# A change to a kernel

A Trainium2 kernel in raw Bass. Each change is traced through the code before it is run; then its result is given, and at the end why.

## The inputs

From the reference program:

~~~python
D_MODEL = 1024
BATCH = 1
SEQ = 512
DEPTH = 1
MEM_LEN = 256
FOX_HEADS = 8
FOX_HEAD_DIM = 64
DSA_HEADS = 8
DSA_HEAD_DIM = 64
IDX_HEADS = 8
IDX_DIM = 64
MEM_HEADS = 4
MEM_HEAD_DIM = 128
BRANCH_WIDTH = 512
N_BRANCHES = 3
D_FF = 2816
ROPE_THETA = 10000.0
Q_BLOCK = 128
TOPK_MAX = 256
EPS = 1e-6
SPLIT_SIZES = (
    BRANCH_WIDTH, BRANCH_WIDTH, BRANCH_WIDTH,
    FOX_HEADS,
    BRANCH_WIDTH, DSA_HEAD_DIM, DSA_HEAD_DIM,
    IDX_HEADS * IDX_DIM, IDX_DIM, IDX_HEADS,
    BRANCH_WIDTH,
    N_BRANCHES * D_MODEL,
)
SPLIT_POINTS = tuple(int(v) for v in np.cumsum(SPLIT_SIZES)[:-1])
D_IN = int(sum(SPLIT_SIZES))
D_MIX = D_MODEL
C_CONV = D_MIX // 2
C_POOL = D_MIX - C_CONV
CONV_HEADS = 8
CONV_WIDTH = 31
POOL_WINDOWS = (2, 4, 8, 16)
N_POOL_GROUPS = len(POOL_WINDOWS)
POOL_GROUP = C_POOL // N_POOL_GROUPS
D_IN_2 = 2 * C_CONV + C_POOL
D_FF_2 = ((8 * D_MODEL // 3 + 255) // 256) * 256
RMS_EPS = 1e-6
LN_EPS = 1e-5
_drawn_inputs = setup_inputs
def setup_inputs(seed=0):
    out = dict(first_inputs(seed))
    for name, value in second_inputs(seed + 1).items():
        if name != "x":
            out[name + "_2"] = value
    return out
def setup_inputs(seed=0):
    import zlib
    import numpy as np
    out = dict(_drawn_inputs(seed))
    spreads = {}
    factors = {'ffn1_norm': 4.72,
     'mix_norm': 4.511,
     'mem_norm': 8.0,
     'fox_q_norm': 8.0,
     'fox_k_norm': 8.0,
     'dsa_q_norm': 8.0,
     'dsa_k_norm': 8.0,
     'mem_q_norm': 8.0,
     'mem_k_norm': 8.0,
     'ffn2_norm': 6.614,
     'b_in_2': 38.186,
     'b_dw_2': 20.163,
     'ln_g_2': 84.683,
     'ln_b_2': 200.0,
     'g_mix_2': 8.0,
     's_pool_2': 8.0,
     'g_ffn_2': 8.0}
    for name, (base, spread) in spreads.items():
        noise = np.random.default_rng([zlib.crc32(name.encode()), seed]).standard_normal(out[name].shape)
        drawn = base * np.exp(spread * noise) if base else spread * noise
        out[name] = __import__('jax').numpy.asarray(drawn.astype(out[name].dtype))
    for name, factor in factors.items():
        out[name] = (out[name] * factor).astype(out[name].dtype)
    return out
~~~

## The kernel

This version passes the check below. Parts that the changes do not touch are left out, as marked.

~~~python
from contextlib import ExitStack
import numpy as np
import concourse.bass as bass
from concourse import mybir
ALU = mybir.AluOpType
ACT = mybir.ActivationFunctionType
F32 = mybir.dt.float32
F32R = mybir.dt.float32r
BF16 = mybir.dt.bfloat16
I32 = mybir.dt.int32
P = 128
D = 1024
S = 512
MEM = 256
# ... lines 15 to 18 left out
HD = 64
MHEADS = 4
FF = 2816
FC = FF // P
QB = S // P
# ... lines 24 to 35 left out
RING = 4
# ... lines 37 to 40 left out
DVE_LOWS = 4
WARM = 7
# ... lines 43 to 48 stand in the diff
U_IN = U_DN1 + N_DN
U_BR = U_IN + N_IN
U_WO = U_BR + N_BR
U_GU2 = U_WO + N_WO
U_DN2 = U_GU2 + N_GU
U_IN2 = U_DN2 + N_DN
U_WO2 = U_IN2 + N_IN2
U_GU3 = U_WO2 + N_WO2
U_DN3 = U_GU3 + N_GU
UNITS = U_DN3 + N_DN
# ... lines 59 to 72 left out
WINDOW_OF = (3, 2, 1, 0)
# ... lines 74 to 82 left out
PAIRS, IDX_PAIRS = len(ITEMS) // 2, N_IDX // 2
TURN_LAG, WEIGH_LAG = 1, 2
# ... lines 85 to 102 left out
def build(nc, T):
    ctx = ExitStack()
    with ctx:
        base = [16512]
        def at(name, shape, dt, offset=None):
            size = int(np.prod(shape[1:])) * 4
            if offset is None:
                offset = base[0]
                base[0] += size + (-size) % 32
            return nc.alloc_sbuf_tensor_at(name, shape, dt, offset=offset)
        raw_at = base[0]
        raw = at("raw_weights", [P, RING, DK * P], F32)
        wl = at("weights_low", [P, RING, DK * P], F32R, raw_at)
        wh = at("weights_high", [P, RING, DK * P], F32R)
        h = at("residual", [P, DK, S], F32)
        x_at = base[0]
        xh = at("input_high", [P, DK, S], F32R)
# ... lines 120 to 128 stand in the diff
        fk = at("fox_k", [P, 4, S], F32, big + 9 * K2)
        iq = at("idx_q", [P, 4, S], F32, big + 13 * K2)
# ... lines 131 to 135 left out
        tri = at("triangle", [P, S], F32, big + 26 * K2 + 1024)
# ... lines 137 to 151 left out
        wpool = at("pool_weights", [P, 4, P], F32, big + 28 * K2)
# ... lines 153 to 160 left out
        rstd = at("token_factor", [P, S], F32)
# ... lines 162 to 173 left out
        stat = at("softmax_stats", [P, 3, 4], F32)
# ... lines 175 to 180 stand in the diff
        def v(name, c=0):
            o = VEC_COLS[name][0] + c
            return vec[:, o:o + 1]
# ... lines 184 to 189 left out
        mem_in = at("mem_in", [P, DK, MEM], F32, big + 29 * K2)
# ... lines 191 to 201 left out
        bank = [ctx.enter_context(nc.psum_tensor(f"bank{i}", [P, S], F32)) for i in range(8)]
        sems = {}
        def sem(name):
            if name not in sems:
                sems[name] = ctx.enter_context(nc.semaphore(name))
            return sems[name]
        raw_loaded = [sem(f"raw_loaded{i}") for i in range(RING)]
        high_done, low_done, unit_done = sem("high_done"), sem("low_done"), sem("unit_done")
# ... lines 210 to 254 left out
        for c in range(8, 12):
            end = max(p for p in range(IDX_PAIRS, PAIRS) if chunk_id(2 * p) == c) + WEIGH_LAG
# ... lines 257 to 261 left out
        FINAL_ADDS = 1
# ... lines 263 to 268 stand in the diff
            return [g for g in range(GATES) if GATE_STEP[g] + 1 == n]
# ... lines 270 to 327 left out
        def _(pool):
            def low_part(u, i=None):
                pool.wait_ge(high_done, u + 1 if i is None else i * RING + (u + 1))
                pool.tensor_tensor(wl[:, u % RING, :], raw[:, u % RING, :], wh[:, u % RING, :].bitcast(F32),
                                   ALU.subtract).then_inc(low_done, 1)
            def low_parts(first, end):
                start, stop = -(-first // RING), end // RING
                for u in range(first, start * RING):
                    low_part(u)
                with pool.Fori(start, stop) as i:
                    for s in range(RING):
                        low_part(s, i)
                for u in range(stop * RING, end):
                    low_part(u)
            added_up = [0]
            def add_square(total, square):
                pool.tensor_tensor(total, total, square, ALU.add).then_inc(sem("squares_added"), 1)
                added_up[0] += 1
                pool.wait_ge(sem("squares_added"), added_up[0])
            def add_squares(name):
# ... lines 348 to 357 stand in the diff
                low_part(U_IN + j)
# ... lines 359 to 363 left out
                if IN_STEPS[i] in NORM:
                    k, n = upto_step(IN_STEPS, NORM, i), tokens(IN_STEPS[i])
                    pool.wait_ge(sem("in_square_high"), k)
                    pool.tensor_tensor(sq_low[k % 2][:, 0:n], sq_in[k % 2][:, 0:n], sq_high[k % 2][:, 0:n].bitcast(F32),
                                       ALU.subtract).then_inc(sem("in_square_low"), 1)
            for g in range(GATES):
                low_part(gate_unit(g) + 2)
                if g == GATES - 1:
                    pool.wait_ge(sem("out_split"), 12)
                    low_part(U_BR + 2)
                pool.wait_ge(sem("gates_out"), g + 1)
# ... lines 375 to 381 stand in the diff
                pool.tensor_tensor(tiles[8][:, :], first, conv[:, c, :], ALU.add).then_inc(sem("conv_totalled"), 1)
# ... lines 383 to 387 left out
            low_part(U_IN2 + 11)
            pool.wait_ge(sem("conv_done"), 2)
# ... lines 390 to 396 stand in the diff
                pool.wait_ge(sem("out_gained"), m + 1)
                pool.tensor_tensor(out_t[:, m, :], out_t[:, m, :], rstd[:, :], ALU.mult).then_inc(sem("pool_out_ready"), 1)
        @block.tensor
        def _(pe):
# ... lines 401 to 405 left out
            def project(u, out, rh, rl, low_at, n=S, inside=None, behind=None, low=low_done):
                pe.wait_ge(low, low_at)
                for k in range(DK):
                    mm = products(out, u, k, rh[:, k, 0:n], rl[:, k, 0:n], k == 0, k == DK - 1)
                    if k == DK - 1:
                        mm.then_inc(unit_done, 1)
                    if k == behind:
                        inside()
            def spread_unit(u, rh, rl, low_at, first=(), held=(None,)):
                pe.wait_ge(low_done, low_at)
                for m in first or range(DK):
                    if first and m == held[0]:
                        pe.wait_ge(sem(held[1]), held[2])
                    mm = products(bank[m][:, :], u, m, rh, rl, bool(first), False)
                mm.then_inc(unit_done, 1)
            def spread_last(name, u, first, second):
                pe.wait_ge(low_done, u + 2)
                for m in range(DK):
                    mm = products(bank[m][:, :], u, m, *first, False, False)
                    if m == DK - 1:
                        mm.then_inc(unit_done, 1)
                    mm = products(bank[m][:, :], u + 1, m, *second, False, True)
                    mm.then_inc(sem(f"{name}_gathered") if m < DK - 1 else unit_done, 1)
# ... lines 429 to 463 left out
            def gate_up(name, feed, u0):
                pair_start(feed, u0, bank[0][:, :], bank[1][:, :])
                if feed == "ffn1":
                    project(u0 + 2, bank[2][:, :], xh, xl, len(FIRST) + 1, inside=lambda: sums(feed), behind=DK - 1,
                            low=sem("first_low"))
                    project(u0 + 3, bank[3][:, :], xh, xl, len(FIRST) + 2, inside=lambda: spread_factor(feed), behind=2,
                            low=sem("first_low"))
# ... lines 471 to 496 stand in the diff
# ... lines 497 to 543 left out
                        pe.wait_ge(sem("triangle_loaded"), 16)
# ... lines 545 to 560 left out
            pe.wait_ge(sem("zeroed"), 1)
# ... lines 562 to 568 stand in the diff
                    if g < 2:
                        pe.wait_ge(sem("in_taken"), len(IN_STEPS) - 2 * (g == 0))
                    for k in range(DK):
                        for part in range(3):
                            if k == 0 and part == 0:
                                pe.wait_ge(low_done, u + 1)
# ... lines 575 to 705 left out
            for f in range(N_WO - 2):
                pe.wait_ge(sem("merged_low"), f + 1)
                spread_unit(U_WO + f, mgh[:, f, :], mgl[:, f, :], U_WO + f + 1,
                            first=(6, 7, 0, 1, 2, 3, 4, 5) if f == 0 else (), held=(3, "branches_read", DK))
# ... lines 710 to 716 stand in the diff
                if c == 1:
# ... lines 718 to 731 left out
                    pe.wait_ge(sem("pool_weights_loaded"), 16)
# ... lines 733 to 786 left out
            for c in range(2):
                pe.wait_ge(sem("mixed_low"), 4 + c + 1)
                spread_unit(U_WO2 + 4 + c, wo2_high[:, c, :], wo2_low[:, c, :], U_WO2 + 4 + c + 1)
# ... lines 790 to 796 stand in the diff
                    mm = pe.matmul(bank[4][:, b:b + 1], square[:, b * P:(b + 1) * P], ones[:, 0:1],
                                   start=(first and b == 0), stop=(last and b == QB - 1), skip_group_check=True)
# ... lines 799 to 805 stand in the diff
            last_sums(tiles[0], True, False)
# ... lines 807 to 809 left out
            last_sums(tiles[DK - 1], False, True).then_inc(sem("norm_sum"), 1)
# ... lines 811 to 818 left out
        def _(act):
            def high(u, i=None):
                wait, trip = (lambda c: c) if i is None else (lambda c: i * 4 + c), u // RING + 1
                act.wait_ge(raw_loaded[u % RING], 16 * trip if i is None else i * 16 + 16 * trip)
                if u >= RING or i is not None:
                    act.wait_ge(unit_done, wait(u - RING + 1))
                act.copy(wh[:, u % RING, :], raw[:, u % RING, :]).then_inc(high_done, 1)
            def after(u, i=None):
                if u + LEAD < UNITS:
                    high(u + LEAD, i=i)
# ... lines 829 to 836 left out
            def feed_root(name, src, n=QB, count=D, bias=0):
                act.wait_ge(sem("norm_sum"), nth(name))
                act.activation(root[:, 0, 0:n], src[:, 0:n], ACT.Sqrt, bias=eps[:, bias:bias + 1], scale=1.0 / count
                               ).then_inc(sem("norm_root"), 1)
# ... lines 841 to 852 left out
            def stepped():
                n_steps = len(IN_STEPS)
                for j in range(n_steps + FLUSH):
# ... lines 856 to 889 left out
                        act.wait_ge(sem("mem_loaded"), 16)
# ... lines 891 to 899 left out
                    if 0 <= i < n_steps and IN_STEPS[i] in ROPE:
# ... lines 901 to 907 left out
                        for to in range(0, HD if kind in ("dk", "ik") else P, half):
                            of = to + (half if to % HD == 0 else -half)
# ... lines 910 to 914 left out
                    for t, step in ((ki, 0), (kd, IN_STEPS.index("dk"))):
                        if j == step + 4:
# ... lines 917 to 942 stand in the diff
                act.activation(sin[:, :], ang[:, :], ACT.Sin).then_inc(sem("sine"), 1)
# ... lines 944 to 959 stand in the diff
# ... lines 960 to 962 left out
            for m in range(DK):
                if m in FIRST_AT:
                    part = FIRST_AT.index(m)
                    u, cols = FIRST[part]
                    act.wait_ge(raw_loaded[u] if part >= 3 else sem(f"first_raw{part}"), 16)
                    act.copy(wh[:, u, cols], raw[:, u, cols]).then_inc(high_done if part >= 3 else sem("first_high"), 1)
# ... lines 969 to 975 left out
            for m in range(DK):
                if m == 5:
                    high(3)
                feed_square(m)
# ... lines 980 to 986 stand in the diff
            def bias(hd):
# ... lines 988 to 1056 left out
            for u in range(U_BR, U_BR + N_BR):
                if u >= U_BR + 2:
                    after(u)
                for m in range(DK):
                    if U_BR + (12 * m + 11) // DK == u:
                        act.wait_ge(sem("merge_summed"), m + 1)
                        act.copy(mgh[:, m, :], tiles[3 + m % 2][:, :]).then_inc(sem("merged_high"), 1)
                        if m + 2 < DK:
                            sigmoids(m + 2)
            for u in range(U_WO, U_GU2 - 1):
# ... lines 1067 to 1073 stand in the diff
                for b in range(STACK // 2, STACK):
# ... lines 1075 to 1088 left out
                act.copy(wo2_high[:, 4 + g, :], ymix_pool[:, g, :]).then_inc(sem("mixed_high"), 1)
# ... lines 1090 to 1122 left out
            for c in range(4):
                act.wait_ge(sem("ln_scaled"), c + 1)
                act.activation(ymix[:, c, :], ymix[:, c, :], ACT.Silu, bias=v("ln_b_2", c)).then_inc(sem("ln_out"), 1)
                act.wait_ge(sem("ln_out"), c + 1)
                act.copy(wo2_high[:, c, :], ymix[:, c, :]).then_inc(sem("mixed_high"), 1)
                if c in (0, 2):
                    after(U_WO2 + 2 + c // 2)
            for u in range(U_WO2 + 4, U_GU3 - 1):
# ... lines 1131 to 1137 stand in the diff
                act.wait_ge(sem("residual_added"), added("final", m))
# ... lines 1139 to 1144 left out
            act.copy(rstd[:, :], bank[6][:, :]).then_inc(sem("out_factor"), 1)
        @block.vector
        def _(dve):
            owned = [0]
            def own(ins):
                owned[0] += 1
                ins.then_inc(sem("dve_own"), 1)
                dve.wait_ge(sem("dve_own"), owned[0])
            def low(name, gain, m):
# ... lines 1154 to 1188 left out
            def feed(name, gain, gathered, u_last, share, parts=True, count=DK):
                for m in range(count):
                    if m < DK - 1:
                        dve.wait_ge(sem(f"{gathered}_gathered"), m + 1)
                    else:
                        dve.wait_ge(unit_done, u_last + 1)
# ... lines 1195 to 1197 left out
                    if parts and m:
# ... lines 1199 to 1225 stand in the diff
                    if j - MEM_STEP == 12:
                        inverse("mem", MEM // P)
                    if j < n_steps:
# ... lines 1229 to 1234 left out
                        dve.wait_ge(unit_done, U_IN + j + 1)
# ... lines 1236 to 1239 left out
                    if 0 <= i < n_steps and IN_STEPS[i] in TURN:
# ... lines 1241 to 1249 left out
                        else:
                            for b in range(QB):
                                ins = dve.tensor_tensor(forget[:, 0, b, :], src[:, b, 0:HEADS],
# ... lines 1253 to 1312 left out
            for m in range(DK):
                if m in FIRST_AT:
                    part = FIRST_AT.index(m)
                    if part >= 3:
                        dve.wait_ge(high_done, part - 2)
# ... lines 1318 to 1322 left out
                low("ffn1", "ffn1_norm", m)
# ... lines 1324 to 1330 stand in the diff
            for name, scale in (("fox_q_norm", HD ** -0.5), ("dsa_q_norm", HD ** -0.5), ("mem_q_norm", P ** -0.5)):
                own(dve.tensor_scalar(v(name), v(name), scale, None, ALU.mult))
# ... lines 1333 to 1337 left out
            for part in TURN_PARTS:
                own(dve.scalar_tensor_tensor(out=ang[:, :], in0=turns[:, :], scalar=-part, in1=ang[:, :],
                                             op0=ALU.mult, op1=ALU.add))
# ... lines 1341 to 1346 stand in the diff
            feed("mix", "mix_norm", "g1", U_IN - 1, 0.5)
# ... lines 1348 to 1360 left out
            def shift(n):
                kind, hd, q, ext = ITEMS[n]
                s, c = n - N_IDX, n % 4
                if kind == "fox":
                    add = fbias[hd % 4][:, 0:ext]
# ... lines 1366 to 1413 left out
            for m in range(DK):
# ... lines 1415 to 1419 left out
                for n in range(3):
                    ins = dve.tensor_tensor(tiles[n][:, :], bank[3 * (m % 2) + n][:, :], gate_slot(n * DK + m),
# ... lines 1422 to 1428 left out
                                  ).then_inc(sem("merge_summed"), 1)
# ... lines 1430 to 1436 stand in the diff
                own(dve.tensor_tensor(ident_stack[:, :], ident_stack[:, :], ident[:, s * BLOCK:(s + 1) * BLOCK], ALU.add))
# ... lines 1438 to 1469 left out
            def taps():
                for c, count in DVE_TAPS.items():
                    for k in range(count):
# ... lines 1473 to 1475 left out
                        else:
                            ins = dve.scalar_tensor_tensor(out=conv[:, c, :] if k == count - 1 else total, in0=src,
# ... lines 1478 to 1489 left out
                dve.wait_ge(sem("mixed_high"), i + 1)
# ... lines 1491 to 1541 left out
            for c in range(4):
                dve.wait_ge(sem("mixed_high"), 4 + c + 1)
                dve.tensor_tensor(wo2_low[:, c, :], ymix[:, c, :], wo2_high[:, c, :].bitcast(F32), ALU.subtract
# ... lines 1545 to 1551 stand in the diff
                                         in1=h[:, DK - 1, :], op0=ALU.mult, op1=ALU.add
# ... lines 1553 to 1565 left out
def column_units(w):
    n = w.shape[1] // P
    return w.reshape(DK, P, n, P).transpose(2, 1, 0, 3).reshape(n, P, DK * P)
# ... lines 1569 to 1575 stand in the diff
    pools = np.stack([b[k, m] for k, m in POOL_HALF]).reshape(4, DK, P, P).transpose(0, 2, 1, 3)
# ... lines 1577 to 1589 left out
def pair_units(w):
    u = column_units(w)
    order = [x for c in range(4) for x in (c, 4 + c)] + [8 + g for g in WINDOW_OF]
# ... lines 1593 to 1626 left out
    tri = np.ones((P, S), np.float32)
# ... lines 1628 to 1659 left out
~~~

## The check

Each version is built for the chip and then run in the instruction-level simulator with its race detector on. The run must end, and the outputs must be finite and agree with the reference within bounds. A version can fail by a data race, a semaphore race, a deadlock, NaN or inf, wrong values, a read of memory that it has not written, or a refusal by the build. The simulator fills memory that was never written with NaN and refuses most reads of bytes that still belong to an earlier tile.

## Change 1, to the kernel above

~~~diff
--- before.py
+++ after.py
@@ -43,6 +43,10 @@
 IN_STEPS = (["ik"] + ["fq"] * 4 + ["fk"] * 4 + ["iq", "mq", "iq", "dq"] + ["fv", "km", "vm", "dq"] * 3
             + ["fv", "km", "vm", "dk", "mq", "iq", "mq", "mq", "iq"])
 GATES = 3 * DK
+PLAIN = 4
+MIXED = FC - PLAIN
+HALF = S // 2
+D_OF, E_OF, F_OF, G_OF, B21, B22, B11, B12 = range(8)
 N_GU, N_DN, N_IN, N_BR, N_WO, N_IN2, N_WO2 = 2 * FC, FC, len(IN_STEPS) + GATES, 12, 8, 12, 8
 U_GU1 = 0
 U_DN1 = U_GU1 + N_GU
@@ -120,9 +124,18 @@
         xl = at("input_low", [P, DK, S], F32R)
         big = base[0]
         base[0] += 2 * FC * S * 4
-        hh = at("hidden_high", [P, FC, S], F32R, big)
-        hl = at("hidden_low", [P, FC, S], F32R, big + FC * S * 4)
         K2 = S * 4
+        hid_a = at("hidden_first", [P, 12, S], F32, x_at + 4 * K2)
+        hid_b = at("hidden_rest", [P, FC - 12, S], F32, big + 12 * K2)
+        hl_a = at("hidden_low_first", [P, 12, S], F32R, x_at + 4 * K2)
+        hl_b = at("hidden_low_rest", [P, FC - 12, S], F32R, big + 12 * K2)
+        hh_a = at("hidden_high_first", [P, 4, S], F32R, x_at)
+        hh_b = at("hidden_high_mid", [P, 14, S], F32R, big + 22 * K2)
+        hh_c = at("hidden_high_end", [P, 4, S], F32R, big + 39 * K2)
+        xmix = [at(f"input_mixed{k}", [P, 7, S], F32R, big + o * K2) for k, o in enumerate((0, 22, 29, 36))]
+        sums = [at(f"weight_sum{e}", [P, S], F32, big + (7 + e) * K2) for e in range(3)]
+        sum_l = [at(f"weight_sum_low{e}", [P, S], F32R, big + (7 + e) * K2) for e in range(3)]
+        sum_h = [at(f"weight_sum_high{e}", [P, S], F32R, big + o * K2) for e, o in enumerate((10, 11, 43))]
         fq = at("fox_q", [P, 4, S], F32, big)
         kd = at("dsa_k", [P, S], F32, big + 4 * K2)
         fv = at("fox_v", [P, QB, BW], F32, big + 5 * K2)
@@ -175,6 +188,8 @@
         root = at("token_root", [P, 2, QB], F32)
         t_at = base[0]
         tiles = [at(f"tile{i}", [P, S], F32) for i in range(9)]
+        xsum = [at("input_sums0", [P, 8, HALF], F32, big + 12 * K2), at("input_sums1", [P, 8, HALF], F32, t_at + 4 * K2)]
+        work = at("pair_work", [P, 2, 4, HALF], F32, t_at + 2 * K2)
         ident_h = at("identity_half", [P, P], BF16)
         mask_h = at("causal_mask_half", [P, P], BF16, big + 28 * K2 + 1536)
         assert base[0] <= 229368, base[0]
@@ -263,6 +278,17 @@
         MEM_STEP = 0
         SEARCH0 = HEADS // 2
         FORGET_STEP = 9
+        GAIN = {"ffn1": "ffn1_norm", "ffn2": "ffn2_norm", "ffn3": "g_ffn_2"}
+        def hidden(f):
+            return hid_a[:, f, :] if f < 12 else hid_b[:, f - 12, :]
+        def hidden_low(f):
+            return hl_a[:, f, :] if f < 12 else hl_b[:, f - 12, :]
+        def hidden_high(f):
+            return hh_a[:, f, :] if f < 4 else hh_b[:, f - 4, :] if f < 18 else hh_c[:, f - 18, :]
+        def before(name, count):
+            return ("g1", "g2", "g3").index(name) * count
+        def halves_of(tile):
+            return tile.rearrange("p (a n) -> p a n", n=HALF)
         def gate_unit(g):
             return U_IN + len(IN_STEPS) + g
         def gates_at(n):
@@ -348,10 +374,32 @@
                 for m in range(1, POOL_SQUARES):
                     pool.wait_ge(sem("input_square"), fed(name, m))
                     add_square(tiles[0][:, :], tiles[m][:, :])
+            def mixed_input_low(name, k):
+                pool.wait_ge(sem("mixed_high"), before(name, 4) + k + 1)
+                pool.tensor_tensor(xmix[k][:, :, HALF:], xsum[k % 2][:, 0:7, :], xmix[k][:, :, 0:HALF].bitcast(F32),
+                                   ALU.subtract).then_inc(sem("mixed_low_first"), 1)
+            def gate_up_lows(name, first, u0):
+                for u in range(first, u0 + 2 * PLAIN):
+                    low_part(u)
+                    if u in (u0 + 4, u0 + 5):
+                        mixed_input_low(name, u - u0 - 4)
+                with pool.Fori(0, MIXED // 2) as i:
+                    for c in range(2):
+                        u = u0 + 2 * (PLAIN + c)
+                        for e in range(2):
+                            pool.wait_ge(sem("sum_high"), before(name, 54) + i * 6 + (3 * c + e + 1))
+                            pool.wait_ge(sem("sums"), before(name, 72) + i * 8 + (4 * c + 2 * e + 2))
+                            pool.tensor_tensor(sum_l[e][:, :], sums[e][:, :], sum_h[e][:, :].bitcast(F32), ALU.subtract
+                                               ).then_inc(sem("sum_low"), 1)
+                        pool.wait_ge(high_done, i * 4 + (u + 2))
+                        for s in (u % RING, (u + 1) % RING):
+                            pool.tensor_tensor(wl[:, s, :], raw[:, s, :], wh[:, s, :].bitcast(F32), ALU.subtract
+                                               ).then_inc(low_done, 1)
             pool.wait_ge(sem("first_low"), len(FIRST) + DVE_LOWS - 2)
             pool.sem_inc(low_done, DVE_LOWS)
             pool.wait_ge(sem("squares_totalled"), DK - 1)
-            low_parts(DVE_LOWS, U_IN + 2)
+            gate_up_lows("g1", DVE_LOWS, U_GU1)
+            low_parts(U_DN1, U_IN + 2)
             add_squares("mix")
             pool.wait_ge(sem("squares_totalled"), totalled("mix"))
             for j in range(2, len(IN_STEPS) + 2):
@@ -375,7 +423,8 @@
                 pool.tensor_tensor(gate_slot(g), gate_slot(g), rstd[:, :], ALU.mult).then_inc(sem("gates_scaled"), 1)
             low_parts(U_BR + 3, U_GU2 + 2)
             add_squares("ffn2")
-            low_parts(U_GU2 + 2, U_IN2 + 2)
+            gate_up_lows("g2", U_GU2 + 2, U_GU2)
+            low_parts(U_DN2, U_IN2 + 2)
             add_squares("mix2")
             low_parts(U_IN2 + 2, U_IN2 + 11)
             def conv_total(first, c):
@@ -390,7 +439,8 @@
             conv_total(tiles[8][:, :], 3)
             low_parts(U_IN2 + 12, U_GU3 + 2)
             add_squares("ffn3")
-            low_parts(U_GU3 + 2, UNITS)
+            gate_up_lows("g3", U_GU3 + 2, U_GU3)
+            low_parts(U_DN3, UNITS)
             add_squares("final")
             pool.wait_ge(sem("out_factor"), 1)
             for m in range(POOL_OUT):
@@ -471,26 +521,55 @@
                 else:
                     project(u0 + 2, bank[2][:, :], xh, xl, u0 + 3, inside=lambda: spread_factor(feed), behind=1)
                     project(u0 + 3, bank[3][:, :], xh, xl, u0 + 4)
-                with pe.Fori(1, FC // 2) as i:
+                for c in range(2, PLAIN):
+                    pe.wait_ge(sem("ff_banks"), before(name, FC) + c - 1)
+                    for g in range(2):
+                        u = u0 + 2 * c + g
+                        project(u, bank[2 * (c % 2) + g][:, :], xh, xl, u + 1)
+                pe.wait_ge(sem("mixed_low_first"), before(name, 2) + 2)
+                pe.wait_ge(sem("mixed_low_last"), before(name, 2) + 2)
+                with pe.Fori(0, MIXED // 2) as i:
                     for c in range(2):
-                        pe.wait_ge(sem(f"{name}_banks"), i * 2 + (c - 1))
-                        for g in range(2):
-                            project(u0 + 2 * c + g, bank[2 * c + g][:, :], xh, xl, i * 4 + (u0 + 2 * c + g + 1))
-            def down(name, feed, u0):
-                pe.wait_ge(sem(f"{feed}_factor"), 1)
-                pe.wait_ge(sem(f"{name}_split"), 3)
-                for f in range(2):
-                    spread_unit(u0 + f, hh[:, f, :], hl[:, f, :], u0 + f + 1, first=(4, 5, 6, 7, 0, 1, 2, 3) if f == 0 else (), held=(0, f"{name}_banks", FC))
-                pe.wait_ge(sem(f"{name}_split"), FC)
-                with pe.Fori(0, (FC - 6) // 4) as i:
+                        pe.wait_ge(sem("ff_banks"), before(name, FC) + i * 2 + (c + PLAIN - 1))
+                        mixed_pair(name, i, c, u0 + 2 * (PLAIN + c))
+            def mixed_product(out, high, low, of):
+                for k in range(4):
+                    w = slice(k * P, (k + 1) * P)
+                    pe.matmul(out, high[:, w], xmix[k][:, of, 0:HALF], start=k == 0, stop=False)
+                    pe.matmul(out, low[:, w], xmix[k][:, of, 0:HALF], start=False, stop=False)
+                    mm = pe.matmul(out, high[:, w], xmix[k][:, of, HALF:], start=False, stop=k == 3)
+                return mm
+            def mixed_pair(name, i, c, u):
+                gate, up, b = u % RING, (u + 1) % RING, 4 - 4 * c
+                first, second = slice(0, HALF), slice(HALF, S)
+                pe.wait_ge(sem("sum_low"), before(name, 36) + i * 4 + (2 * c + 1))
+                mixed_product(bank[b + 1][:, first], sum_h[0], sum_l[0], G_OF).then_inc(sem("sums_read"), 1)
+                pe.wait_ge(sem("sum_low"), before(name, 36) + i * 4 + (2 * c + 2))
+                mixed_product(bank[b][:, second], sum_h[1], sum_l[1], E_OF).then_inc(sem("sums_read"), 1)
+                pe.wait_ge(sem("last_sum_low"), before(name, 18) + i * 2 + (c + 1))
+                mixed_product(bank[b + 2][:, second], sum_h[2], sum_l[2], B22).then_inc(sem("sums_read"), 1)
+                pe.wait_ge(low_done, i * 4 + (u + 1))
+                mixed_product(bank[b + 1][:, second], wh[:, gate, 0:S], wl[:, gate, 0:S], D_OF)
+                mixed_product(bank[b + 2][:, first], wh[:, gate, S:2 * S], wl[:, gate, S:2 * S], F_OF).then_inc(unit_done, 1)
+                pe.wait_ge(low_done, i * 4 + (u + 2))
+                mixed_product(bank[b][:, first], wh[:, up, 0:S], wl[:, up, 0:S], B11).then_inc(sem("six"), 1)
+                mixed_product(bank[b + 3][:, first], wh[:, up, S:2 * S], wl[:, up, S:2 * S], B21).then_inc(unit_done, 1)
+            def down(name, u0):
+                pe.wait_ge(sem("ff_banks"), before(name, FC) + FC - 1)
+                for f in range(4):
+                    pe.wait_ge(sem("ff_split"), before(name, FC) + f + 1)
+                    spread_unit(u0 + f, hidden_high(f), hidden_low(f), u0 + f + 1,
+                                first=(4, 5, 6, 7, 0, 1, 2, 3) if f == 0 else (), held=(0, "ff_banks", before(name, FC) + FC))
+                with pe.Fori(0, 2) as i:
                     for c in range(4):
-                        f = bass.ds(i * 4 + (c + 2), 1)
-                        spread_unit(u0 + 2 + c, hh[:, f, :].rearrange("p a n -> p (a n)"),
-                                    hl[:, f, :].rearrange("p a n -> p (a n)"), i * 4 + (u0 + c + 3))
-                pe.wait_ge(sem(f"{name}_split"), FC + 1)
-                for f in range(FC - 4, FC - 2):
-                    spread_unit(u0 + f, hh[:, f, :], hl[:, f, :], u0 + f + 1)
-                spread_last(name, u0 + FC - 2, (hh[:, FC - 2, :], hl[:, FC - 2, :]), (hh[:, FC - 1, :], hl[:, FC - 1, :]))
+                        pe.wait_ge(sem("ff_split"), before(name, FC) + i * 4 + (c + 5))
+                        spread_unit(u0 + 4 + c, hh_b[:, bass.ds(i * 4 + c, 1), :].rearrange("p a n -> p (a n)"),
+                                    hl_a[:, bass.ds(i * 4 + (c + 4), 1), :].rearrange("p a n -> p (a n)"), i * 4 + (u0 + c + 5))
+                for f in range(12, FC - 2):
+                    pe.wait_ge(sem("ff_split"), before(name, FC) + f + 1)
+                    spread_unit(u0 + f, hidden_high(f), hidden_low(f), u0 + f + 1)
+                pe.wait_ge(sem("ff_split"), before(name, FC) + FC)
+                spread_last(name, u0 + FC - 2, *((hidden_high(f), hidden_low(f)) for f in (FC - 2, FC - 1)))
             def late_sums(i):
                 return i == 1 or (0 <= i < len(IN_STEPS) and IN_STEPS[i] == "km")
             def head_sums(i):
@@ -562,7 +641,7 @@
             for _ in range(WARM):
                 pe.matmul(bank[7][:, 0:MEM], km[:, 0, 0:P], km[:, 0, :], start=True, stop=True)
             gate_up("g1", "ffn1", U_GU1)
-            down("g1", "ffn1", U_DN1)
+            down("g1", U_DN1)
             def gate_products():
                 for g in range(GATES):
                     u = gate_unit(g)
@@ -710,7 +789,7 @@
             pe.wait_ge(sem("merged_low"), DK)
             spread_last("wo", U_WO + N_WO - 2, (mgh[:, DK - 2, :], mgl[:, DK - 2, :]), (mgh[:, DK - 1, :], mgl[:, DK - 1, :]))
             gate_up("g2", "ffn2", U_GU2)
-            down("g2", "ffn2", U_DN2)
+            down("g2", U_DN2)
             def conv_taps(c):
                 pe.wait_ge(sem(f"stacked_low{c}"), 16 * STACK * STACK // 2)
                 pe.wait_ge(sem(f"stacked_high{c}"), 16 * STACK * STACK // 2)
@@ -790,7 +869,7 @@
             pe.wait_ge(sem("mixed_low"), DK)
             spread_last("wo2", U_WO2 + 6, (wo2_high[:, 2, :], wo2_low[:, 2, :]), (wo2_high[:, 3, :], wo2_low[:, 3, :]))
             gate_up("g3", "ffn3", U_GU3)
-            down("g3", "ffn3", U_DN3)
+            down("g3", U_DN3)
             pe.wait_ge(sem("residual_added"), added("final", 4))
             def last_sums(square, first, last):
                 for b in range(QB):
@@ -799,7 +878,7 @@
                 return mm
             def keep_warm(n):
                 for _ in range(n):
-                    pe.matmul(bank[0][:, :], wh[:, (UNITS - 1) % RING, 0:P], hh[:, FC - 1, :], start=True, stop=True)
+                    pe.matmul(bank[0][:, :], wh[:, (UNITS - 1) % RING, 0:P], hidden_high(FC - 1), start=True, stop=True)
             pe.wait_ge(sem("residual_added"), added("final", 0))
             keep_warm(3)
             pe.wait_ge(sem("squares_totalled"), totalled("ffn3") + FINAL_ADDS)
@@ -917,26 +996,56 @@
                             act.wait_ge(sem("in_roped"), upto_step(IN_STEPS, ROPE, step))
                             act.dma_start(t[HD:P, :], t[0:HD, :]).then_inc(sem("shared_keys"), 16)
             def gate_up(name, feed_name, u0):
-                def pair(i):
+                def silu(c, at):
+                    act.wait_ge(sem("ff_gate"), before(name, FC) + at)
+                    act.activation(tiles[c][:, :], tiles[c][:, :], ACT.Silu).then_inc(sem("ff_silu"), 1)
+                def mixed_input(k):
+                    act.wait_ge(sem("mixed"), before(name, 4) + k + 1)
+                    act.copy(xmix[k][:, :, 0:HALF], xsum[k % 2][:, 0:7, :]).then_inc(sem("mixed_high"), 1)
+                def sum_highs(q, i=None):
+                    def at(n, step):
+                        return n if i is None else i * step + n
+                    u = u0 + 2 * (PLAIN + q)
+                    act.wait_ge(sem("sums"), before(name, 72) + at(4 * q + 1, 8))
+                    act.copy(sum_h[0][:, :], sums[0][:, :]).then_inc(sem("sum_high"), 1)
+                    high(u + 1, i=i)
+                    act.wait_ge(sem("sums"), before(name, 72) + at(4 * q + 2, 8))
+                    act.copy(sum_h[1][:, :], sums[1][:, :]).then_inc(sem("sum_high"), 1)
+                    act.wait_ge(sem("sums"), before(name, 72) + at(4 * q + 3, 8))
+                    high(u, i=i)
+                    act.wait_ge(sem("sums"), before(name, 72) + at(4 * q + 4, 8))
+                    act.copy(sum_h[2][:, :], sums[2][:, :]).then_inc(sem("sum_high"), 1)
+                for c in range(PLAIN):
+                    if u0 + 2 * c and c < 3:
+                        after(u0 + 2 * c)
+                    if c == 0:
+                        feed_root(feed_name, bank[4])
+                        if u0:
+                            after(u0 + 1)
+                    silu(c % 2, c + 1)
+                    if c in (1, 2):
+                        after(u0 + 2 * c + 1)
+                    if c == 0:
+                        mixed_input(0)
+                        mixed_input(1)
+                    elif c < 3:
+                        mixed_input(c + 1)
+                    if c == 2:
+                        sum_highs(0)
+                sum_highs(1)
+                with act.Fori(0, MIXED // 2 - 1) as i:
                     for c in range(2):
-                        if u0 or i is not None:
-                            after(u0 + 2 * c, i)
-                        if c == 0 and i is None:
-                            feed_root(feed_name, bank[4])
-                            if u0:
-                                after(u0 + 1)
-                        one = (0 if i is None else i * 2) + (c + 1)
-                        act.wait_ge(sem(f"{name}_gate"), one)
-                        act.activation(tiles[c][:, :], tiles[c][:, :], ACT.Silu).then_inc(sem(f"{name}_silu"), 1)
-                        if i is not None or (u0 and c):
-                            after(u0 + 2 * c + 1, i)
-                        act.wait_ge(sem(f"{name}_act"), one)
-                        f = bass.ds(i * 2 + c, 1) if i is not None else slice(c, c + 1)
-                        act.copy(hh[:, f, :].rearrange("p a n -> p (a n)"), tiles[2 + c][:, :]
-                                 ).then_inc(sem(f"{name}_high"), 1)
-                pair(None)
-                with act.Fori(1, FC // 2) as i:
-                    pair(i)
+                        silu(c, i * 2 + (PLAIN + c + 1))
+                        sum_highs(c + 2, i)
+                for c in range(2):
+                    silu(c, FC - 1 + c)
+                    high(u0 + N_GU + c)
+                    if c == 0:
+                        for f in range(4):
+                            hidden_split(name, f)
+            def hidden_split(name, f):
+                act.wait_ge(sem("ff_hidden"), before(name, FC) + (PLAIN + f + 1 if f < MIXED else f - MIXED + 1))
+                act.copy(hidden_high(f), hidden(f)).then_inc(sem("ff_high"), 1)
             def rotary_tables():
                 act.wait_ge(sem("angles"), 1)
                 act.activation(turns[:, :], ang[:, :], ACT.Abs).then_inc(sem("act_own"), 1)
@@ -944,16 +1053,15 @@
                 act.wait_ge(sem("act_own"), 1)
                 act.activation(cos[:, :], turns[:, :], ACT.Sin, bias=eps[:, 2:3], scale=-1.0
                                ).then_inc(sem("sine"), 1)
-            def down(u0, loads=(), between=None):
-                for f in range(2):
+            def down(name, u0, loads=(), between=None):
+                for f in range(FC - 2):
                     after(u0 + f)
-                if between:
-                    between()
-                with act.Fori(0, (FC - 6) // 4) as i:
-                    for c in range(4):
-                        after(u0 + 2 + c, i)
-                for f in range(FC - 4, FC - 2):
-                    after(u0 + f)
+                    if f == 0:
+                        act.wait_ge(unit_done, u0)
+                    for j in ((2 * f + 4, 2 * f + 5) if f < 2 else (f + 6,) if f + 6 < FC else ()):
+                        hidden_split(name, j)
+                    if f == 1 and between:
+                        between()
                 for dst, src, name in loads:
                     act.dma_start(dst, T[src]).then_inc(sem(name), 16)
                 after(u0 + FC - 2)
@@ -980,7 +1088,7 @@
             high(4)
             high(5)
             gate_up("g1", "ffn1", U_GU1)
-            down(U_DN1, ((mem_in[:, :, :], "mem_t", "mem_loaded"), (tri[:, :], "triangle", "triangle_loaded")),
+            down("g1", U_DN1, ((mem_in[:, :, :], "mem_t", "mem_loaded"), (tri[:, :], "triangle", "triangle_loaded")),
                  rotary_tables)
             feed("mix", "mix_norm", U_IN - 1)
             stepped()
@@ -1067,7 +1175,7 @@
                 after(u)
             feed("ffn2", "ffn2_norm", U_GU2 - 1)
             gate_up("g2", "ffn2", U_GU2)
-            down(U_DN2, ((wpool[:, :, :], "pool_weights", "pool_weights_loaded"),))
+            down("g2", U_DN2, ((wpool[:, :, :], "pool_weights", "pool_weights_loaded"),))
             feed("mix2", "g_mix_2", U_IN2 - 1)
             def stack(c):
                 act.wait_ge(sem("glu_done"), c + 1)
@@ -1131,7 +1239,7 @@
                 after(u)
             feed("ffn3", "g_ffn_2", U_GU3 - 1)
             gate_up("g3", "ffn3", U_GU3)
-            down(U_DN3)
+            down("g3", U_DN3)
             act.activation(root[:, 0, 0:1], eps[:, 0:1], ACT.Sqrt).then_inc(sem("act_own"), 1)
             act.wait_ge(sem("act_own"), 4)
             for m in range(DK):
@@ -1199,27 +1307,104 @@
                         low(name, gain, m - 1)
                 if parts:
                     low(name, gain, DK - 1)
-            def gate_up(name, u0):
-                dve.sem_inc(sem(f"{name}_split"), 1)
-                with dve.Fori(0, FC // 2) as i:
-                    for c in range(2):
-                        one = i * 2 + (c + 1)
-                        dve.wait_ge(unit_done, i * 4 + (u0 + 2 * c + 1))
-                        dve.tensor_tensor(tiles[c][:, :], bank[2 * c][:, :], rstd[:, :], ALU.mult
-                                          ).then_inc(sem(f"{name}_gate"), 1)
-                        dve.wait_ge(unit_done, i * 4 + (u0 + 2 * c + 2))
-                        dve.wait_ge(sem(f"{name}_split"), one)
-                        dve.tensor_tensor(tiles[2 + c][:, :], bank[2 * c + 1][:, :], rstd[:, :], ALU.mult
-                                          ).then_inc(sem(f"{name}_banks"), 1)
-                        dve.wait_ge(sem(f"{name}_silu"), one)
-                        dve.wait_ge(sem(f"{name}_banks"), one)
-                        dve.tensor_tensor(tiles[2 + c][:, :], tiles[2 + c][:, :], tiles[c][:, :], ALU.mult
-                                          ).then_inc(sem(f"{name}_act"), 1)
-                        dve.wait_ge(sem(f"{name}_high"), one)
-                        f = bass.ds(i * 2 + c, 1)
-                        dve.tensor_tensor(hl[:, f, :].rearrange("p a n -> p (a n)"), tiles[2 + c][:, :],
-                                          hh[:, f, :].rearrange("p a n -> p (a n)").bitcast(F32), ALU.subtract
-                                          ).then_inc(sem(f"{name}_split"), 1)
+            def gate_up(name, feed_name, u0):
+                def plain(c):
+                    p = c % 2
+                    dve.wait_ge(unit_done, u0 + 2 * c + 1)
+                    dve.tensor_tensor(tiles[p][:, :], bank[2 * p][:, :], rstd[:, :], ALU.mult
+                                      ).then_inc(sem("ff_gate"), 1)
+                    dve.wait_ge(unit_done, u0 + 2 * c + 2)
+                    dve.tensor_tensor(tiles[2 + p][:, :], bank[2 * p + 1][:, :], rstd[:, :], ALU.mult
+                                      ).then_inc(sem("ff_banks"), 1)
+                    dve.wait_ge(sem("ff_silu"), before(name, FC) + c + 1)
+                    dve.wait_ge(sem("ff_banks"), before(name, FC) + c + 1)
+                    dve.tensor_tensor(hidden(MIXED + c), tiles[2 + p][:, :], tiles[p][:, :], ALU.mult
+                                      ).then_inc(sem("ff_hidden"), 1)
+                def mixed_input(k):
+                    t, gain = xsum[k % 2], GAIN[feed_name]
+                    if k >= 2:
+                        dve.wait_ge(sem("mixed_low_first"), before(name, 2) + k - 1)
+                    own(dve.scalar_tensor_tensor(out=t[:, B11:B12 + 1, :], in0=halves_of(h[:, k, :]), scalar=v(gain, k),
+                                                 in1=halves_of(rstd[:, :]), op0=ALU.mult, op1=ALU.mult))
+                    own(dve.scalar_tensor_tensor(out=t[:, B21:B22 + 1, :], in0=halves_of(h[:, k + 4, :]), scalar=v(gain, k + 4),
+                                                 in1=halves_of(rstd[:, :]), op0=ALU.mult, op1=ALU.mult))
+                    own(dve.tensor_tensor(t[:, D_OF:G_OF + 1:G_OF - D_OF, :], t[:, B12:B12 + 1, :].to_broadcast([P, 2, HALF]),
+                                          t[:, B22:B11 + 1, :], ALU.subtract))
+                    own(dve.tensor_tensor(t[:, E_OF, :], t[:, D_OF, :], t[:, B11, :], ALU.subtract))
+                    dve.tensor_tensor(t[:, F_OF, :], t[:, B21, :], t[:, E_OF, :], ALU.add).then_inc(sem("mixed"), 1)
+                def mixed_input_low(k):
+                    dve.wait_ge(sem("mixed_high"), before(name, 4) + k + 1)
+                    dve.tensor_tensor(xmix[k][:, :, HALF:], xsum[k % 2][:, 0:7, :], xmix[k][:, :, 0:HALF].bitcast(F32),
+                                      ALU.subtract).then_inc(sem("mixed_low_last"), 1)
+                def weight_sums(q, i=None):
+                    def at(n, step):
+                        return n if i is None else i * step + n
+                    u = u0 + 2 * (PLAIN + q)
+                    gate, up = raw[:, u % RING, :], raw[:, (u + 1) % RING, :]
+                    dve.wait_ge(raw_loaded[u % RING], at(16 * (u // RING + 1), 16))
+                    if q:
+                        dve.wait_ge(sem("sums_read"), before(name, 54) + at(3 * q - 2, 6))
+                    dve.tensor_tensor(sums[0][:, :], gate[:, 0:S], gate[:, S:2 * S], ALU.add).then_inc(sem("sums"), 1)
+                    dve.wait_ge(raw_loaded[(u + 1) % RING], at(16 * ((u + 1) // RING + 1), 16))
+                    if q:
+                        dve.wait_ge(sem("sums_read"), before(name, 54) + at(3 * q - 1, 6))
+                    dve.wait_ge(sem("sums"), before(name, 72) + at(4 * q + 1, 8))
+                    dve.tensor_tensor(sums[1][:, :], sums[0][:, :], up[:, 0:S], ALU.add).then_inc(sem("sums"), 1)
+                    dve.tensor_tensor(gate[:, 0:S], gate[:, 0:S], up[:, 0:S], ALU.add).then_inc(sem("sums"), 1)
+                    if q:
+                        dve.wait_ge(sem("sums_read"), before(name, 54) + at(3 * q, 6))
+                    dve.wait_ge(sem("sums"), before(name, 72) + at(4 * q + 2, 8))
+                    dve.tensor_tensor(sums[2][:, :], sums[1][:, :], up[:, S:2 * S], ALU.add).then_inc(sem("sums"), 1)
+                    dve.wait_ge(sem("sum_high"), before(name, 54) + at(3 * q + 3, 6))
+                    dve.tensor_tensor(sum_l[2][:, :], sums[2][:, :], sum_h[2][:, :].bitcast(F32), ALU.subtract
+                                      ).then_inc(sem("last_sum_low"), 1)
+                def combine(p, out, i=None):
+                    def at(n, step):
+                        return n if i is None else i * step + n
+                    c = p % 2
+                    b, w, gate = 4 - 4 * c, work[:, c, :, :], halves_of(tiles[c][:, :])
+                    q1, n6 = bank[b][:, 0:HALF], bank[b][:, HALF:S]
+                    dve.wait_ge(sem("six"), before(name, 18) + at(p + 1, 2))
+                    dve.tensor_tensor(w[:, 2, :], q1, n6, ALU.add).then_inc(sem("partial"), 1)
+                    dve.wait_ge(sem("partial"), before(name, 36) + at(2 * p + 1, 4))
+                    dve.tensor_tensor(w[:, 1:4:2, :], w[:, 2:3, :].to_broadcast([P, 2, HALF]), halves_of(bank[b + 1][:, :]),
+                                      ALU.subtract).then_inc(sem("partial"), 1)
+                    dve.wait_ge(sem("partial"), before(name, 36) + at(2 * p + 2, 4))
+                    dve.tensor_tensor(gate[:, 0, :], bank[b + 2][:, 0:HALF], w[:, 3, :], ALU.subtract)
+                    dve.tensor_tensor(gate[:, 1, :], bank[b + 1][:, 0:HALF], w[:, 3, :], ALU.subtract
+                                      ).then_inc(sem("ff_gate"), 1)
+                    dve.tensor_tensor(w[:, 1, :], w[:, 1, :], bank[b + 2][:, HALF:S], ALU.add)
+                    dve.wait_ge(unit_done, at(u0 + 2 * (PLAIN + p) + 2, 4))
+                    dve.tensor_tensor(w[:, 0, :], q1, bank[b + 3][:, 0:HALF], ALU.add).then_inc(sem("ff_banks"), 1)
+                    dve.wait_ge(sem("ff_silu"), before(name, FC) + at(PLAIN + p + 1, 2))
+                    dve.wait_ge(sem("ff_banks"), before(name, FC) + at(PLAIN + p + 1, 2))
+                    dve.tensor_tensor(out, gate, w[:, 0:2, :], ALU.mult).then_inc(sem("ff_hidden"), 1)
+                plain(0)
+                mixed_input(0)
+                mixed_input(1)
+                plain(1)
+                mixed_input(2)
+                mixed_input_low(2)
+                mixed_input(3)
+                plain(2)
+                mixed_input_low(3)
+                weight_sums(0)
+                plain(3)
+                weight_sums(1)
+                for first, end, t in ((0, 6, hid_a), (6, MIXED // 2 - 1, hid_b)):
+                    with dve.Fori(first, end) as i:
+                        for c in range(2):
+                            f = bass.ds(i * 2 + (c - 2 * first), 1)
+                            combine(c, t[:, f, :].rearrange("p a (b n) -> p (a b) n", n=HALF), i)
+                            weight_sums(c + 2, i)
+                combine(MIXED - 2, halves_of(hidden(MIXED - 2)))
+                split_hidden(name, 0, 4)
+                combine(MIXED - 1, halves_of(hidden(MIXED - 1)))
+            def split_hidden(name, first, end):
+                for f in range(first, end):
+                    dve.wait_ge(sem("ff_high"), before(name, FC) + f + 1)
+                    dve.tensor_tensor(hidden_low(f), hidden(f), hidden_high(f).bitcast(F32), ALU.subtract
+                                      ).then_inc(sem("ff_split"), 1)
             def stepped():
                 n_steps = len(IN_STEPS)
                 for j in range(n_steps + FLUSH):
@@ -1324,7 +1509,8 @@
             dve.wait_ge(high_done, 3)
             first_low(2, slice(0, DK * P))
             factor("ffn1")
-            gate_up("g1", U_GU1)
+            gate_up("g1", "ffn1", U_GU1)
+            split_hidden("g1", 4, 8)
             dve.wait_ge(sem("constants_loaded"), 16 * 4)
             dve.tensor_copy(ident_h[:, :], ident[:, :])
             dve.wait_ge(sem("vectors_loaded"), 16)
@@ -1341,6 +1527,7 @@
             dve.tensor_scalar(ang[:, :], ang[:, :], PI_BELOW, -PI_BELOW, ALU.min, ALU.max
                               ).then_inc(sem("angles"), 1)
             dve.wait_ge(sem("sine"), 2)
+            split_hidden("g1", 8, FC)
             for to in range(0, P, HD):
                 half = slice(to, to + HD // 2)
                 dve.tensor_scalar(sin[half, :], sin[half, :], -1.0, None, ALU.mult).then_inc(sem("sine_signed"), 1)
@@ -1430,7 +1617,8 @@
                 merge_low(m)
             feed("ffn2", "ffn2_norm", "wo", U_GU2 - 1, 1.0)
             factor("ffn2")
-            gate_up("g2", U_GU2)
+            gate_up("g2", "ffn2", U_GU2)
+            split_hidden("g2", 4, FC)
             dve.wait_ge(unit_done, U_DN2 + 18)
             own(dve.tensor_tensor(ident_stack[:, :], ident[:, 0:BLOCK], ident[:, BLOCK:2 * BLOCK], ALU.add))
             for s in range(2, STACK):
@@ -1545,7 +1733,8 @@
                                   ).then_inc(sem("mixed_low"), 1)
             feed("ffn3", "g_ffn_2", "wo2", U_GU3 - 1, 1.0)
             factor("ffn3")
-            gate_up("g3", U_GU3)
+            gate_up("g3", "ffn3", U_GU3)
+            split_hidden("g3", 4, FC)
             def last_residual():
                 dve.wait_ge(unit_done, UNITS)
                 dve.scalar_tensor_tensor(out=h[:, DK - 1, :], in0=bank[DK - 1][:, :], scalar=1.0,
@@ -1569,7 +1758,8 @@
 def row_units(w):
     return w.reshape(-1, P, D)
 def gate_up_units(gate, up):
-    g, u = column_units(gate), column_units(up)
+    order = [*range(MIXED, FC), *range(MIXED)]
+    g, u = column_units(gate)[order], column_units(up)[order]
     return np.stack([g, u], axis=1).reshape(-1, P, DK * P)
 def mixed_units(w):
     b = w.reshape(DK, P, DK, P).transpose(0, 2, 1, 3)
~~~

### Trace

1. Hunks, in order.
 - Constants: `PLAIN`=4, `MIXED`=18, `HALF`=256, seven operand indices.
 - Layout: hidden tensors overlay `x_at` and `big`; adds `xmix`, `sums`, `sum_l`, `sum_h`, `xsum`, `work`.
 - Helpers: `hidden*`, `before`, `halves_of`.
 - Pool: `gate_up_lows` replaces part of `low_parts`; touches `mixed_high`, `sum_low`, `high_done`, `low_done`.
 - PE: `mixed_pair` on banks 0-3/4-7, new `down`, `keep_warm` operand.
 - ACT: `gate_up` with `after`, `sum_highs`, `mixed_input`, `hidden_split`; new `down`.
 - DVE: `plain`, `mixed_input`, `weight_sums`, `combine`, `split_hidden`.
 - Callers, and the host order of gate/up units.

2. Layout in units of K2 = 2048 bytes. `hid_a` spans x_at+4..16, ending exactly at `big`. `hid_b` is big+12..22, `hh_b` 22..36, `hh_c` 39..43, and `hh_a` x_at+0..4. `xmix` occupies 0..7, 22..29, 29..36 and 36..43. The sums sit at 7, 8, 9 and their highs at 10, 11, 43, inside the 44 available. `xsum[0]` is big+12..16, `xsum[1]` tiles 4-7, `work` tiles 2-5. `base[0]` does not grow, because every new tensor has an explicit offset.

3. Is the seven-product algebra right? Let A11, A12 be the gate halves, A21, A22 the up halves. `mixed_input` gives D=B12-B22, G=B12-B11, E=D-B11, F=B21+E. First gate half: A12·F - A21·B11 - (A11+A12+A21)E + (A11+A21)D = A11·B11 + A12·B21. Second gate half reduces to A11·B12 + A12·B22. `w[:,1]` reduces to A21·B12 + A22·B22, and `w[:,0]` is A21·B11 + A22·B21. The values are right, with `rstd` folded into the input.

4. `sums[0]` is reused by `sum_l[0]` at the same bytes. Pool overwrites it after `sums` 4q+2, when `sums[1]` has been formed, and after `sum_high` 3q+1. `sums[1]` is overwritten after `sums` 4q+4. The next trip's DVE write waits for `sums_read` 3q-2, so for q=1 it waits for 1, PE's read of pair 0. A middle trip, q=9, waits for 25 and the last, q=17, for 49. These hold.

5. Raw up weights: DVE reads them for `sums[2]` (fourth increment). Pool's in-place `wl` write comes after `sums` 4c+4. ACT's `high(u)` comes after 4q+3, the in-place A11+A21. Both are ordered.

6. Banks: pair 0 uses 4-7 and waits for `ff_banks` 3; pair 1 uses 0-3 and waits for 4, after `plain(3)`. Pair p waits for p+3, which `combine(p-2)` supplies. No conflict is visible.

7. How many highs does ACT make in g1? `LEAD` is not printed, but the old code fixes it. Before `gate_up("g1")` stand `high(3)`, `high(4)`, `high(5)`. With `u0`=0 the old `pair(None)` called no `after`, and the first loop trip (i=1) called `after(0, i)`, unit 4+LEAD. That must be unit 6, so LEAD=2. The new ending agrees: `high(u0 + N_GU + c)` makes units 44 and 45, then `down` starts at `after(44)`, which must be unit 46.

8. New ACT `gate_up` with u0=0. c=0: `u0 + 2 * c` is 0, no call. c=1: `if u0 + 2 * c and c < 3` is `2 and True`, so `after(2)` issues `high(4)`; then `if c in (1, 2)` issues `after(3)`, which is `high(5)`. c=2: `high(6)`, `high(7)`. `sum_highs(0)` then does 9 and 8. For g2 and g3 the same calls make u0+2..u0+7 once each, which is correct. Does the g1 caller drop its own highs? The hunk keeps `high(4)`, `high(5)` as context just before `gate_up("g1", ...)`. Units 4 and 5 are therefore split twice.

9. What does the second `high(4)` touch? Its waits are `raw_loaded[0]` 32 and `unit_done` 1, both already met by the first `high(4)`. It then runs `act.copy(wh[:, 0, :], raw[:, 0, :])`. After the first copy `high_done` reached 5, so Pool's `low_part(4)` may write `wl[:, 0, :]`, whose address is `raw_at`: the same bytes the second copy reads. ACT has waited for `ff_gate` 1 and `mixed` 2, neither of which follows that Pool write. PE's unit 4 (c=2) waits for `ff_banks` 1 and `low_done` 5, then reads `wh[:, 0, :]`. Nothing orders that read with ACT's second write. The overlap is a race between ACT and Pool on slot 0, and between ACT and PE on `wh` slot 0. If the second copy lands late, `wh` holds the residue instead of the weight.

10. The damage continues. `high_done` is two ahead, so Pool's wait for units 6 and 7 (7 and 8) can be met by the duplicates before those splits exist. Pool would then subtract a `wh` slot still being rewritten.

11. A second place: is `mixed_high` a fresh name? It is not. The retained code counts it from zero in the mixer: `dve.wait_ge(sem("mixed_high"), i + 1)` and `4 + c + 1`. The new `mixed_input` adds 4 in g1 and 4 in g2, so the value is 8 before any `wo2_high` copy. Every mixer wait up to 8 passes at once, and DVE can read `wo2_high` before ACT writes it. In g3 `before(name, 4) + k + 1` is 9..12 while the count is already 16, so those waits are void too. This is again unordered access, but later in the run.

12. `sums` also names something PE calls as `sums(feed)`. Its definition is not printed; if it is local to the PE block, it shadows the list only there, and `mixed_pair` never reads the list. Nothing is concluded from it.

13. Ranking: the duplicate `high(4)` comes first, in the first gate/up phase, on every schedule that reaches c=1. No wait orders it against Pool or PE. The `mixed_high` collision would fail later in the same way. The expected first report is a data race on weight slot 0 or 1, with wrong values as the alternative if it is not reported.

Verdict before the run: it fails with a data race (chance of passing: 4 in 100).

### Result

The version was refused by the build.

~~~text
AssertionError: tensor_tensor: in0 and in1 cannot both be in PSUM; an instruction reads at most one non-scalar input from PSUM (copy one to SBUF first)
  line 1254, in build: @block.vector
  line 1512, in _: gate_up("g1", "ffn1", U_GU1)
  line 1398, in gate_up: combine(c, t[:, f, :].rearrange("p a (b n) -> p (a b) n", n=HALF), i)
  line 1368, in combine: dve.tensor_tensor(w[:, 2, :], q1, n6, ALU.add).then_inc(sem("partial"), 1)
~~~

## Trying a fix

The message refuses line 1368: in `combine`, `q1` and `n6` are both slices of `bank[b]`, and a VectorE instruction may take only one tensor from PSUM. Lines 1398 and 1512 are its callers. The same slip stands in `w[:, 0, :]`, which adds `q1` and `bank[b + 3]`. One copy of `q1` into `w[:, 0, :]` serves both sums. The copy needs its own `partial` count, since the next instruction reads it: three a pair, six a trip, 54 a phase. `own` would not do, because its count is fixed at build and `combine` runs in a loop. Two faults behind this one are mended too: step 8's second splits of units 4 and 5, by dropping the early pair, and step 11's shared `mixed_high`, by a separate name.

~~~diff
--- before.py
+++ after.py
@@ -376,5 +376,5 @@
                     add_square(tiles[0][:, :], tiles[m][:, :])
             def mixed_input_low(name, k):
-                pool.wait_ge(sem("mixed_high"), before(name, 4) + k + 1)
+                pool.wait_ge(sem("mixed_input_high"), before(name, 4) + k + 1)
                 pool.tensor_tensor(xmix[k][:, :, HALF:], xsum[k % 2][:, 0:7, :], xmix[k][:, :, 0:HALF].bitcast(F32),
                                    ALU.subtract).then_inc(sem("mixed_low_first"), 1)
@@ -1002,5 +1002,5 @@
                 def mixed_input(k):
                     act.wait_ge(sem("mixed"), before(name, 4) + k + 1)
-                    act.copy(xmix[k][:, :, 0:HALF], xsum[k % 2][:, 0:7, :]).then_inc(sem("mixed_high"), 1)
+                    act.copy(xmix[k][:, :, 0:HALF], xsum[k % 2][:, 0:7, :]).then_inc(sem("mixed_input_high"), 1)
                 def sum_highs(q, i=None):
                     def at(n, step):
@@ -1086,6 +1086,4 @@
                     high(3)
                 feed_square(m)
-            high(4)
-            high(5)
             gate_up("g1", "ffn1", U_GU1)
             down("g1", U_DN1, ((mem_in[:, :, :], "mem_t", "mem_loaded"), (tri[:, :], "triangle", "triangle_loaded")),
@@ -1334,5 +1332,5 @@
                     dve.tensor_tensor(t[:, F_OF, :], t[:, B21, :], t[:, E_OF, :], ALU.add).then_inc(sem("mixed"), 1)
                 def mixed_input_low(k):
-                    dve.wait_ge(sem("mixed_high"), before(name, 4) + k + 1)
+                    dve.wait_ge(sem("mixed_input_high"), before(name, 4) + k + 1)
                     dve.tensor_tensor(xmix[k][:, :, HALF:], xsum[k % 2][:, 0:7, :], xmix[k][:, :, 0:HALF].bitcast(F32),
                                       ALU.subtract).then_inc(sem("mixed_low_last"), 1)
@@ -1366,9 +1364,11 @@
                     q1, n6 = bank[b][:, 0:HALF], bank[b][:, HALF:S]
                     dve.wait_ge(sem("six"), before(name, 18) + at(p + 1, 2))
-                    dve.tensor_tensor(w[:, 2, :], q1, n6, ALU.add).then_inc(sem("partial"), 1)
-                    dve.wait_ge(sem("partial"), before(name, 36) + at(2 * p + 1, 4))
+                    dve.tensor_copy(w[:, 0, :], q1).then_inc(sem("partial"), 1)
+                    dve.wait_ge(sem("partial"), before(name, 54) + at(3 * p + 1, 6))
+                    dve.tensor_tensor(w[:, 2, :], w[:, 0, :], n6, ALU.add).then_inc(sem("partial"), 1)
+                    dve.wait_ge(sem("partial"), before(name, 54) + at(3 * p + 2, 6))
                     dve.tensor_tensor(w[:, 1:4:2, :], w[:, 2:3, :].to_broadcast([P, 2, HALF]), halves_of(bank[b + 1][:, :]),
                                       ALU.subtract).then_inc(sem("partial"), 1)
-                    dve.wait_ge(sem("partial"), before(name, 36) + at(2 * p + 2, 4))
+                    dve.wait_ge(sem("partial"), before(name, 54) + at(3 * p + 3, 6))
                     dve.tensor_tensor(gate[:, 0, :], bank[b + 2][:, 0:HALF], w[:, 3, :], ALU.subtract)
                     dve.tensor_tensor(gate[:, 1, :], bank[b + 1][:, 0:HALF], w[:, 3, :], ALU.subtract
@@ -1376,5 +1376,5 @@
                     dve.tensor_tensor(w[:, 1, :], w[:, 1, :], bank[b + 2][:, HALF:S], ALU.add)
                     dve.wait_ge(unit_done, at(u0 + 2 * (PLAIN + p) + 2, 4))
-                    dve.tensor_tensor(w[:, 0, :], q1, bank[b + 3][:, 0:HALF], ALU.add).then_inc(sem("ff_banks"), 1)
+                    dve.tensor_tensor(w[:, 0, :], w[:, 0, :], bank[b + 3][:, 0:HALF], ALU.add).then_inc(sem("ff_banks"), 1)
                     dve.wait_ge(sem("ff_silu"), before(name, FC) + at(PLAIN + p + 1, 2))
                     dve.wait_ge(sem("ff_banks"), before(name, FC) + at(PLAIN + p + 1, 2))
~~~

Every sum in `combine` now takes one PSUM input. The copy stays in `w[:, 0, :]` until its last use, and the bank is still released only by `ff_banks`. Units 4 and 5 are split once, at c=1, before Pool and PE need them. The mixer's `mixed_high` again counts from zero. The new `partial` counts close at 54 a phase. What remains is the left-out code: the place of the rotary tables, other uses of `mixed`, `sums` or `partial`, and the raw loads' waits. Chance of passing: 60 in 100.

The patched version passed the check.

The run confirms that the build accepts one PSUM input per sum and that the patched version is correct in the simulator; it was not run on a chip. The operand fault is cured. The renamed semaphore and the dropped pair were not tested alone. "Lines 1398 and 1512 are its callers" is wrong for 1512, which calls `gate_up`. Given up: the splits of units 4 and 5 before `gate_up`, and one more DVE copy per pair.

## Why change 1 failed

The deciding rule is the builder's: one instruction reads at most one non-scalar input from PSUM. The Trainium skill's page "PSUM — Partial Sum Buffer" gives the same limit for VectorE. The loops that the change removed kept to it: they multiplied each bank by `rstd`, an SBUF tensor.

On a chip. The build refuses this version, so no program exists and nothing reaches a chip.

The trace in hindsight. Step 3 traced the values of `combine` and step 6 its bank waits, but neither asked in which memory the two inputs of `w[:, 2, :]` lie. That they were legal was assumed. `q1, n6 = bank[b][:, 0:HALF], bank[b][:, HALF:S]`, read beside `nc.psum_tensor(f"bank{i}", ...)`, shows it before any run.

Step 13 ranked only faults met while running, although a build refusal precedes all of them. Its expected first report, a data race on weight slot 0 or 1, and the verdict's data race were therefore wrong in kind: the first report was the builder's refusal.

The two faults named there are supported by the printed code, the second splits only with `LEAD` = 2, which step 7 infers because its line is left out; dropping the early pair rests on the same value. No run reached either fault unmended: the build refused the first version, and the patched version mends both together with the operand fault. Step 1 miscounts the new indices: `D_OF` to `B12` are eight names, from `range(8)`, of which `xmix` takes the first seven. Step 11's 8 increments of `mixed_high` before the mixer are rightly counted.

To carry over. When a change adds VectorE arithmetic on matmul results, resolve every alias such as `q1` and `n6` to its memory and check that no instruction takes more than one non-scalar input from PSUM, before tracing its semaphores.
